# A change to a kernel

A Trainium2 kernel in Tile. Each change is traced through the code before it is run; then its result is given, and at the end why.

## The inputs

From the reference program:

~~~python
D_MODEL = 2048
BATCH = 1
SEQ = 256
DEPTH = 1
D_MIX = D_MODEL
D_FOX = D_MIX // 2
D_HGRN = D_MIX - D_FOX
FOX_HEADS = 8
FOX_HEAD_DIM = D_FOX // FOX_HEADS
HGRN_EXPAND = 128
HGRN_HEADS = D_HGRN // HGRN_EXPAND
HGRN_DV = D_HGRN // HGRN_HEADS
D_FF = 5632
CONV_WIDTH = 3
PLE_DIM = 256
Q_BLOCK = 128
CHUNK = 64
EPS = 1e-6
OFF_FOX_K = D_FOX
OFF_FOX_V = 2 * D_FOX
OFF_FOX_F = 3 * D_FOX
OFF_HG_Q = OFF_FOX_F + FOX_HEADS
OFF_HG_F = OFF_HG_Q + D_HGRN
OFF_HG_I = OFF_HG_F + D_HGRN
OFF_HG_G = OFF_HG_I + D_HGRN
N_IN = OFF_HG_G + D_HGRN
N_MIXERS = 2
GRID_W = 64
NA_HEADS = 16
NA_HEAD_DIM = D_MODEL // NA_HEADS
WIN_H = 8
WIN_W = 16
ML_PROJ_FACTOR = 2
ML_INNER = ML_PROJ_FACTOR * D_MODEL
ML_HEADS = 4
ML_HEAD_DIM = ML_INNER // ML_HEADS
ML_QKV_BLOCK = 4
ML_CONV_K = 4
ML_CHUNK = 64
MLP_HIDDEN = 4 * D_MODEL
RMS_EPS = 1e-6
LN_EPS = 1e-5
_drawn_inputs = setup_inputs
def setup_inputs(seed=0):
    out = dict(first_inputs(seed))
    for name, value in second_inputs(seed + 1).items():
        if name != "x":
            out[name + "_2"] = value
    return out
def setup_inputs(seed=0):
    import zlib
    import numpy as np
    out = dict(_drawn_inputs(seed))
    spreads = {}
    factors = {'g_mix_pre': 3.326,
     'g_hgrn_out': 8.0,
     'g_mix_post': 7.411,
     'g_ffn_pre': 7.154,
     'conv_b': 7.525,
     'g_ffn_post': 8.0,
     'g_ple_in': 8.0,
     'g_ple_post': 8.0,
     'norm_mix_2': 8.0,
     'norm_mlp_2': 13.58,
     'na_q_gain_2': 8.0,
     'na_k_gain_2': 8.0,
     'na_rel_bias_2': 5.902}
    for name, (base, spread) in spreads.items():
        noise = np.random.default_rng([zlib.crc32(name.encode()), seed]).standard_normal(out[name].shape)
        drawn = base * np.exp(spread * noise) if base else spread * noise
        out[name] = __import__('jax').numpy.asarray(drawn.astype(out[name].dtype))
    for name, factor in factors.items():
        out[name] = (out[name] * factor).astype(out[name].dtype)
    return out
~~~

## The kernel

This version passes the check below. Parts that the changes do not touch are left out, as marked.

~~~python
import math
from contextlib import ExitStack
import concourse.bass as bass
import concourse.tile as tile
from concourse import mybir
from concourse._compat import with_exitstack
F32 = mybir.dt.float32
F32R = mybir.dt.float32r
U8 = mybir.dt.uint8
AF = mybir.ActivationFunctionType
ALU = mybir.AluOpType
AX = mybir.AxisListType.X
P = 128
T = 256
D = 2048
KD = D // P
DF = 5632
HID = 8192
N_IN = 7176
# ... lines 20 to 25 stand in the diff
C_QG = C_CB + 88
C_KG = C_QG + 1
C_BF = C_KG + 1
# ... lines 29 to 35 stand in the diff
    nc = tc.nc
    PSUM = bass.MemoryType.PSUM
    cp = ctx.enter_context(tc.tile_pool(name="cp", bufs=1))
    sp = ctx.enter_context(tc.tile_pool(name="sp", bufs=4))
# ... lines 40 to 74 stand in the diff
            t = xp.tile([P, 4, 512], F32R, name="xt")
            out_.append(t)
        return out_
    def xk(tiles, k):
        return tiles[k // 4][:, k % 4, :]
    def put(dst, a, n, src):
# ... lines 81 to 187 stand in the diff
            fg = s1.tile([P, H * T], F32, name="fg")
            q = s1.tile([P, H * T], F32, name="q")
            kk = s1.tile([P, H * T], F32, name="kk")
            cu = s1.tile([P, H * T], F32, name="cu")
# ... lines 192 to 199 stand in the diff
            nc.scalar.activation(t1, t1, AF.Ln, bias=1.0)
            nc.vector.scalar_tensor_tensor(kk, fg, 0.0, t1, ALU.max, ALU.add)
# ... lines 202 to 213 stand in the diff
                    ps = aux.tile([P, 512], F32, name="ps")
                    for j in range(2):
                        o = (2 * hp + j) * T
                        for b in range(2):
                            sl = slice(o + b * P, o + (b + 1) * P)
                            nc.tensor.matmul(ps[:, j * T + b * P:j * T + (b + 1) * P], lhs[:, sl], rhs[:, sl], start=True, stop=True)
                    m = lv[:, li * P:(li + 1) * P]
                    for b, so in ((0, 0), (1, 256)):
                        nc.vector.copy_predicated(S[:, 2 * hp:2 * hp + 2, so:so + P], m.unsqueeze(1).to_broadcast([P, 2, P]),
                                                  ps.rearrange("p (j b t) -> p j b t", j=2, b=2)[:, :, b, :])
            end = blk(cu)[:, :, 63:64]
            E = s1.tile([P, H * T], F32, name="E", bufs=2)
            nc.vector.tensor_sub(blk(E), end.to_broadcast([P, 4 * H, 64]), blk(cu))
# ... lines 227 to 229 left out
            E2 = s1.tile([P, H * T], F32, name="E", bufs=2)
# ... lines 231 to 237 left out
            ps = aux.tile([P, 512], F32, name="ps")
# ... lines 239 to 241 left out
            for li in range(1, 7):
# ... lines 243 to 246 left out
                if b > 1:
                    E = s1.tile([P, H * T], F32, name="E", bufs=2)
# ... lines 249 to 254 left out
                else:
                    E = s1.tile([P, H * T], F32, name="E", bufs=2)
                    nc.scalar.activation(seg(E)[:, :, 1, :], seg(gl)[:, :, 1, :], AF.Exp)
                    nc.scalar.copy(seg(QK)[:, :, 0, :], seg(kk)[:, :, 0, :])
                    nc.vector.tensor_mul(seg(QK)[:, :, 1, :], seg(q)[:, :, 1, :], seg(E)[:, :, 1, :])
                products(QK, QK, li)
            products(kk, q, 7)
            for tt in range(2):
                po = aux.tile([P, 512], F32, name="ps")
                for h in range(H):
                    o, hs = po[:, h * P:(h + 1) * P], slice(h * P, (h + 1) * P)
                    if tt == 0:
                        nc.tensor.matmul(o, S[:, h, 0:P], iv[:, 0, hs], start=True, stop=True)
                    else:
                        nc.tensor.matmul(o, S[:, h, P:2 * P], iv[:, 0, hs], start=True, stop=False)
# ... lines 270 to 276 stand in the diff
                nc.vector.tensor_mul(y3(y), y3(po), r[:, :H].unsqueeze(2).to_broadcast([P, H, P]))
                nc.vector.tensor_mul(y3(y), y3(y), vc[:, C_GH:C_GH + P].unsqueeze(1).to_broadcast([P, H, P]))
                nc.vector.tensor_mul(y, y, sg[:, tt, :])
                pt = aux.tile([P, 512], F32, name="ps")
                for h in range(H):
                    nc.tensor.transpose(pt[:, h * P:(h + 1) * P], y[:, h * P:(h + 1) * P], ident)
                hi = AT[2 + g][:, :, tt * P:(tt + 1) * P]
                nc.scalar.copy(hi, y3(pt))
                nc.vector.tensor_sub(AT[2 + g][:, :, T + tt * P:T + (tt + 1) * P], y3(pt), hi.bitcast(F32))
        vf = s1.tile([P, 2, 1032], F32, name="vf")
        ls = s1.tile([P, 2, 8], F32, name="ls")
        cq = s1.tile([P, 2, 8], F32, name="cq")
# ... lines 289 to 295 stand in the diff
            nc.scalar.activation(t, f, AF.Abs)
            nc.scalar.activation(t, t, AF.Exp, scale=-1.0)
            nc.scalar.activation(t, t, AF.Ln, bias=1.0)
            nc.vector.scalar_tensor_tensor(ls, f, 0.0, t, ALU.min, ALU.subtract)
            ps = aux.tile([P, 512], F32, name="ps")
            nc.tensor.matmul(ps[:, :8], tri, ls[:, 0, :], start=True, stop=True)
            nc.tensor.matmul(ps[:, 8:16], ones, ls[:, 0, :], start=True, stop=False)
            nc.tensor.matmul(ps[:, 8:16], tri, ls[:, 1, :], start=False, stop=True)
            nc.vector.tensor_copy(cq.rearrange("p h n -> p (h n)"), ps[:, :16])
            ps = aux.tile([P, 512], F32, name="ps")
            nc.tensor.matmul(ps[:8, :P], ls[:, 0, :], tri, start=True, stop=True)
            nc.tensor.matmul(ps[:8, P:T], ls[:, 0, :], ones, start=True, stop=False)
            nc.tensor.matmul(ps[:8, P:T], ls[:, 1, :], tri, start=False, stop=True)
            nc.vector.tensor_scalar_mul(cT, ps[:8, :T], -1.0)
# ... lines 310 to 317 stand in the diff
                t = s1.tile([P, 384], F32, name="pr", bufs=2)
                mx = sp.tile([P, 2], F32, name="mx")
                sm = sp.tile([P, 2], F32, name="sm")
                ps = aux.tile([P, 512], F32, name="ps")
                for qt, n, a in ((0, P, 0), (1, T, P)):
                    o = ps[:, a:a + n]
# ... lines 324 to 326 left out
                    nc.vector.scalar_tensor_tensor(s, o, cq[:, qt, hd:hd + 1], cs[:, K_MSK + T - n:K_MSK + T], ALU.add, ALU.add)
                    nc.vector.reduce_max(mx[:, qt:qt + 1], s, axis=AX, negate=True)
                    nc.scalar.activation(s, s, AF.Exp, bias=mx[:, qt:qt + 1], accum_out=sm[:, qt:qt + 1])
# ... lines 330 to 332 left out
                pt = aux.tile([P, 512], F32, name="ps")
                for b in range(3):
                    nc.tensor.transpose(pt[:, b * P:(b + 1) * P], t[:, b * P:(b + 1) * P], ident)
                pT = s1.tile([P, 384], F32, name="pT", bufs=2)
                nc.scalar.copy(pT, pt[:, :384])
                po = aux.tile([P, 512], F32, name="ps")
                hs = slice(hd * P, (hd + 1) * P)
                nc.tensor.matmul(po[:, :P], vf[:, 0, hs], pT[:, :P], start=True, stop=True)
                nc.tensor.matmul(po[:, P:T], vf[:, 0, hs], pT[:, P:T], start=True, stop=False)
                nc.tensor.matmul(po[:, P:T], vf[:, 1, hs], pT[:, T:], start=False, stop=True)
                put(xk(AT, hd), 0, T, po[:, :T])
        hgrn(0)
        hgrn(1)
        fox_vf()
        for hp in range(4):
# ... lines 348 to 477 stand in the diff
                tk = s3.tile([P, 2, 512], F32, name="tk", bufs=1)
                def evac(h, ps, tk=tk):
                    sh = sp.tile([P, 8], F32, name="ss")
                    for a in range(4):
                        j = s3.tile([P, P], F32, name="junk")
                        nc.scalar.activation(j, ps[:, a * P:(a + 1) * P], AF.Square, scale=rs[h][:, :1], accum_out=sh[:, a:a + 1])
                    r = rstd_of(sh[:, :4], 4, 1.0 / P)
# ... lines 485 to 491 stand in the diff
                        for h in range(2):
                            hd = 2 * ap_ + a
                            nc.tensor.transpose(pt[:, a * T + h * P:a * T + (h + 1) * P], tk[:, h, hd * P:(hd + 1) * P], ident)
                    nc.scalar.mul(hT[:, 2 * ap_:2 * ap_ + 2, :].rearrange("p a t -> p (a t)"), pt, vc[:, gcol:gcol + 1])
                qk.append(hT)
            for a in range(4):
                hd = 4 * ch + a
                bt = s3.tile([P, 512], F32, name="bt")
                nc.sync.dma_start(bt, na_bias[hd])
                ps = aux.tile([P, 512], F32, name="ps")
# ... lines 502 to 508 left out
                for qt in range(2):
                    nc.scalar.activation(t[:, qt, :], t[:, qt, :], AF.Exp, bias=mx[:, qt:qt + 1], accum_out=sm[:, qt:qt + 1])
# ... lines 511 to 513 left out
                pt = aux.tile([P, 512], F32, name="ps")
                for kt in range(2):
                    for qt in range(2):
                        nc.tensor.transpose(pt[:, kt * T + qt * P:kt * T + (qt + 1) * P], t[:, qt, kt * P:(kt + 1) * P], ident)
                pT = s3.tile([P, 512], F32, name="pT")
                nc.scalar.copy(pT, pt)
                po = aux.tile([P, 512], F32, name="ps")
                for kt in range(2):
# ... lines 522 to 570 stand in the diff
    i = np.arange(P)
    c[:, K_ID:K_ID + P] = np.eye(P)
# ... lines 573 to 579 stand in the diff
        m[:, n] = (s == t) if b == 0 else (s // (2 * b) == t // (2 * b)) & (s % (2 * b) < b) & (t % (2 * b) >= b)
    return c, m.reshape(P, -1)
def _arrays(inputs):
    import numpy as np
    g = {k: np.asarray(v) for k, v in inputs.items()}
    col = lambda a: a.reshape(-1, P).T
    vec = np.zeros((P, N_VEC), np.float32)
    for c, n in ((C_GIN, "g_mix_pre"), (C_GFFN, "g_ffn_pre"), (C_GPLE, "g_ple_in"), (C_GNA, "norm_mix_2"), (C_GMLP, "norm_mlp_2")):
        vec[:, c:c + KD] = col(g[n][0])
    for j in range(3):
        vec[:, C_CW + j * 88:C_CW + (j + 1) * 88] = col(g["conv_w"][0, j])
    vec[:, C_CB:C_CB + 88] = col(g["conv_b"][0])
    vec[:, C_QG] = g["na_q_gain_2"][0]
    vec[:, C_KG] = g["na_k_gain_2"][0]
    vec[:, C_BF:C_BF + 8] = g["b_fox_f"][0][None, :]
    vec[:, C_GH:C_GH + P] = g["g_hgrn_out"][0][None, :]
    rel = g["na_rel_bias_2"][0]
    t = np.arange(T)
    r, c = t // 64, t % 64
    start = np.clip(c - 8, 0, 48)
    dr = r[None, :] - r[:, None] + 7
    dc = c[None, :] - c[:, None]
    inside = (c[None, :] >= start[:, None]) & (c[None, :] < start[:, None] + 16)
# ... lines 603 to 615 stand in the diff
    from concourse.bass_utils import run_bass_kernel_spmd
    nc = bacc.Bacc("TRN2", target_bir_lowering=False, num_devices=1)
    arrays, args = {}, []
    for name, a in _arrays(inputs).items():
        a = np.ascontiguousarray(a)
        arrays[f"in_{name}"] = a
        args.append(nc.dram_tensor(f"in_{name}", a.shape, mybir.dt.from_np(a.dtype), kind="ExternalInput").ap())
    args.append(nc.dram_tensor("out_h", (T, D), F32, kind="ExternalOutput").ap())
# ... lines 624 to 626 left out
    return r.results[0]["out_h"].reshape(1, T, D)
~~~

## The check

Each version is built for the chip and then run in the instruction-level simulator with its race detector on. The run must end, and the outputs must be finite and agree with the reference within bounds. A version can fail by a data race, a semaphore race, a deadlock, NaN or inf, wrong values, a read of memory that it has not written, or a refusal by the build. The simulator fills memory that was never written with NaN and refuses most reads of bytes that still belong to an earlier tile. Tile gives a tile its slot at its first write; tiles of one tag take their slots in the order in which the code first writes them, while other ready work may be reordered; a deadlock over slots is found when the kernel is built.

## Change 1, to the kernel above

~~~diff
--- before.py
+++ after.py
@@ -20,6 +20,7 @@
 EPS = 1e-6
 NEG = -1e30
 LEVELS = (64, 32, 16, 8, 4, 2, 1, 0)
+H4 = 4 * T
 C_GIN, C_GFFN, C_GPLE, C_GNA, C_GMLP = 0, 16, 32, 48, 64
 C_CW = 80
 C_CB = C_CW + 3 * 88
@@ -29,7 +30,38 @@
 C_GH = C_BF + 8
 N_VEC = C_GH + 128
 K_ID, K_TRI, K_ONE, K_MSK, K_RST = 0, 128, 256, 384, 640
-N_CST = K_RST + 512
+N_CST = K_RST + T
+FFN_PHASES = ((0, 12), (12, 12), (24, 12), (36, 8))
+MLP_PHASES = ((0, 12), (12, 12), (24, 12), (36, 12), (48, 12), (60, 4))
+def _groups():
+    kd = list(range(KD))
+    chunks = [[(c * 512, 512)] for c in range(4)]
+    g = {}
+    a = []
+    for i in range(2):
+        a += [([(5128 + i * 512, 512)], kd), ([(6152 + i * 512, 512)], kd)]
+        a += [([(c + i * 512 + d * T, T)], kd) for c in (4104, 3080) for d in range(2)]
+    a += [([(2048 + c * 344, 344)], kd) for c in range(3)]
+    for i in range(4):
+        a += [([(i * T, T)], kd), ([(1024 + i * T, T)], kd)]
+    g["w_in"] = a
+    g["w_out"] = [(c, list(range(8, 16)) + list(range(8))) for c in chunks]
+    a = [([(0, T), (DF, T)], kd)]
+    for f in range(2, DF // P, 2):
+        a += [([(f * P, T)], kd), ([(DF + f * P, T)], kd)]
+    g["w_up"] = a
+    g["w_down"] = [(c, list(range(f, f + n))) for f, n in FFN_PHASES for c in chunks]
+    g["w_gate"] = [(c, kd) for c in chunks]
+    g["w_proj"] = [(c, [0, 1]) for c in chunks]
+    g["w_qkv"] = [([(w * D + c * 512, 512)], kd) for c in range(4) for w in (2, 0, 1)]
+    g["w_o"] = [(c, kd) for c in chunks]
+    g["w1"] = [([(0, 512)], kd)] + [([(f * P, T)], kd) for f in range(4, HID // P, 2)]
+    g["w2"] = [(c, list(range(f, f + n))) for f, n in MLP_PHASES for c in chunks]
+    return g
+def _blocks(cols, ks):
+    cn = sum(n for _, n in cols)
+    per = 2048 // cn
+    return [(a, min(per, len(ks) - a)) for a in range(0, len(ks), per)], cn
 @with_exitstack
 def kernel_body(ctx: ExitStack, tc: tile.TileContext, x, p_t, w_in, w_out, g_mix_post, w_up, w_down,
                            g_ffn_post, w_gate, w_proj, g_ple_post, w_qkv, w_o, w1, w2, na_bias, vec, cst, lvl, out, stop=99):
@@ -40,35 +72,48 @@
     xp = ctx.enter_context(tc.tile_pool(name="xp", bufs=8))
     rawp = ctx.enter_context(tc.tile_pool(name="rawp", bufs=2))
     wp = ctx.enter_context(tc.tile_pool(name="wp", bufs=6))
-    mm = ctx.enter_context(tc.tile_pool(name="mm", bufs=5, space=PSUM))
-    aux = ctx.enter_context(tc.tile_pool(name="aux", bufs=3, space=PSUM))
+    mm = ctx.enter_context(tc.tile_pool(name="mm", bufs=2, space=PSUM))
+    aux = ctx.enter_context(tc.tile_pool(name="aux", bufs=4, space=PSUM))
     cs = cp.tile([P, N_CST], F32, name="cs")
     vc = cp.tile([P, N_VEC], F32, name="vc")
     lv = cp.tile([P, len(LEVELS) * P], U8, name="lv")
     eps = cp.tile([P, 1], F32, name="eps")
-    nc.sync.dma_start(cs[:, :K_TRI], cst[:, :K_TRI])
-    nc.sync.dma_start(vc, vec)
+    nc.scalar.dma_start(cs[:, :K_TRI], cst[:, :K_TRI])
+    nc.scalar.dma_start(vc[:, :C_CW], vec[:, :C_CW])
     nc.gpsimd.memset(eps, EPS)
     ident = cs[:, K_ID:K_ID + P]
     def high():
         return tc.high_priority(offset=4000)
-    def weights(w, k0, kn, c0, cn):
-        per, sub = 2048 // cn, 1024 // cn
-        for a in range(0, kn, per):
-            n = min(per, kn - a)
-            raw = rawp.tile([P, per, cn], F32, name="raw")
-            r0 = (k0 + a) * P
-            with high():
-                nc.sync.dma_start(raw[:, :n, :], w[r0:r0 + n * P, c0:c0 + cn].rearrange("(k p) c -> p k c", p=P))
-            for b in range(0, n, sub):
-                m = min(sub, n - b)
-                hi = wp.tile([P, sub, cn], F32R, name="hi")
-                lo = wp.tile([P, sub, cn], F32R, name="lo")
+    srcs = {"w_in": w_in, "w_out": w_out, "w_up": w_up, "w_down": w_down, "w_gate": w_gate, "w_proj": w_proj,
+            "w_qkv": w_qkv, "w_o": w_o, "w1": w1, "w2": w2}
+    todo = {k: list(v) for k, v in _groups().items()}
+    at = dict.fromkeys(srcs, 0)
+    def weights(name, hook=None):
+        cols, ks = todo[name].pop(0)
+        blocks, cn = _blocks(cols, ks)
+        offs = []
+        for _, n in blocks:
+            offs.append(at[name])
+            at[name] += P * n * cn
+        def tiles():
+            sub = 1024 // cn
+            for (_, n), o in zip(blocks, offs):
+                raw = rawp.tile([P, 2048], F32, name="raw")
                 with high():
-                    nc.scalar.copy(hi[:, :m, :], raw[:, b:b + m, :])
-                    nc.vector.tensor_sub(lo[:, :m, :], raw[:, b:b + m, :], hi[:, :m, :].bitcast(F32))
-                for j in range(m):
-                    yield hi[:, j, :], lo[:, j, :]
+                    nc.sync.dma_start(raw[:, :n * cn], srcs[name][o:o + P * n * cn].rearrange("(p f) -> p f", p=P))
+                if hook:
+                    hook.pop(0)()
+                for b in range(0, n, sub):
+                    m = min(sub, n - b)
+                    hi = wp.tile([P, 1024], F32R, name="hi")
+                    lo = wp.tile([P, 1024], F32R, name="lo")
+                    src = raw[:, b * cn:(b + m) * cn]
+                    with high():
+                        nc.scalar.copy(hi[:, :m * cn], src)
+                        nc.vector.tensor_sub(lo[:, :m * cn], src, hi[:, :m * cn].bitcast(F32))
+                    for j in range(m):
+                        yield hi[:, j * cn:(j + 1) * cn], lo[:, j * cn:(j + 1) * cn]
+        return tiles()
     def xtiles(n):
         out_ = []
         for _ in range(n):
@@ -81,107 +126,118 @@
         hi = dst[:, a:a + n]
         nc.scalar.copy(hi, src)
         nc.vector.tensor_sub(dst[:, T + a:T + a + n], src, hi.bitcast(F32))
-    def xform(parts, cn, evac):
-        acc = []
-        for _ in range(2):
-            t = mm.tile([P, 512], F32, name="acc")
-            acc.append(t)
-        n = len(parts)
-        for i, (xt, it) in enumerate(parts):
+    def xform(xs, it, cn, evac, lead=0, pre=None):
+        acc = mm.tile([P, 2, 512], F32, name="acc")
+        n = len(xs)
+        ws = {}
+        for i in range(n + lead):
+            if i < n:
+                if pre:
+                    pre(i)
+                ws[i] = next(it)
+            for h, j in ((0, i), (1, i - lead)):
+                if not 0 <= j < n:
+                    continue
+                wh, wl = ws[j]
+                xh, xl = xs[j][:, h * P:(h + 1) * P], xs[j][:, T + h * P:T + (h + 1) * P]
+                o = acc[:, h, :cn]
+                nc.tensor.matmul(o, xh, wh, start=(j == 0), stop=False)
+                nc.tensor.matmul(o, xh, wl, start=False, stop=False)
+                nc.tensor.matmul(o, xl, wh, start=False, stop=(j == n - 1))
+                if j == n - 1:
+                    evac(h, o)
+    def wform(xs, it, evac):
+        acc = mm.tile([P, 2, 512], F32, name="acc")
+        n = len(xs)
+        for i, x_ in enumerate(xs):
             wh, wl = next(it)
-            for h in range(2):
-                xh, xl = xt[:, h * P:(h + 1) * P], xt[:, T + h * P:T + (h + 1) * P]
-                nc.tensor.matmul(acc[h][:, :cn], xh, wh, start=(i == 0), stop=False)
-                nc.tensor.matmul(acc[h][:, :cn], xh, wl, start=False, stop=False)
-                nc.tensor.matmul(acc[h][:, :cn], xl, wh, start=False, stop=(i == n - 1))
-        for h in range(2):
-            evac(h, acc[h][:, :cn])
-    def wform(parts, nf, evac):
-        acc = []
-        for _ in range(nf):
-            t = mm.tile([P, 512], F32, name="acc")
-            acc.append(t)
-        n = len(parts)
-        for i, (xt, it) in enumerate(parts):
-            wh, wl = next(it)
-            for f in range(nf):
-                fs = slice(f * P, (f + 1) * P)
+            for f in range(2):
+                fs, o = slice(f * P, (f + 1) * P), acc[:, f, :]
                 if i == n - 1:
-                    nc.tensor.matmul(acc[f][:, T:], wl[:, fs], xt[:, :T], start=False, stop=False)
-                    nc.tensor.matmul(acc[f], wh[:, fs], xt, start=(n == 1), stop=True)
+                    nc.tensor.matmul(o[:, T:], wl[:, fs], x_[:, :T], start=False, stop=False)
+                    nc.tensor.matmul(o, wh[:, fs], x_, start=False, stop=True)
                 else:
-                    nc.tensor.matmul(acc[f], wh[:, fs], xt, start=(i == 0), stop=False)
-                    nc.tensor.matmul(acc[f][:, T:], wl[:, fs], xt[:, :T], start=False, stop=False)
-        for f in range(nf):
-            evac(f, acc[f])
-    def parts_of(tiles, ks, it):
-        return [(xk(tiles, k), it) for k in ks]
+                    nc.tensor.matmul(o, wh[:, fs], x_, start=(i == 0), stop=False)
+                    nc.tensor.matmul(o[:, T:], wl[:, fs], x_[:, :T], start=False, stop=False)
+        evac(acc)
+    def ktiles(tiles, ks):
+        return [xk(tiles, k) for k in ks]
+    def add_halves(pool, dst, ps):
+        r = pool.tile([P, 2, T], F32, name="right")
+        nc.scalar.copy(r, ps[:, :, T:])
+        nc.vector.tensor_add(dst, ps[:, :, :T], r)
     def rstd_of(ss, n, scale):
         r = sp.tile([P, 16], F32, name="rstd")
         nc.scalar.activation(r[:, :n], ss, AF.Sqrt, scale=scale, bias=eps)
         nc.vector.reciprocal(r[:, :n], r[:, :n])
         return r
-    def sumsq(junkp, dst, src):
+    def sumsq(junkp, dst, src, name="junk"):
         n = src.shape[-1]
-        j = junkp.tile([P, n], F32, name="junk")
+        j = junkp.tile([P, n], F32, name=name)
         nc.scalar.activation(j, src, AF.Square, accum_out=dst)
     def total(ss4):
         t = sp.tile([P, 1], F32, name="tot")
         nc.vector.reduce_sum(t, ss4, axis=AX)
         return t
-    def diag_of(r):
-        d = sp.tile([P, P], F32, name="diag", bufs=2)
-        nc.vector.tensor_scalar_mul(d, ident, r)
-        return d
-    def transpose_in(src, half, diag, gcol, tiles):
-        for g in range(4):
+    def transpose_in(src, half, c, gcol, tiles):
+        ps = aux.tile([P, 512], F32, name="ps")
+        for j in range(4):
+            nc.tensor.transpose(ps[:, j * P:(j + 1) * P], src[:, c * 512 + j * P:c * 512 + (j + 1) * P], ident)
+        a = half * P
+        for j in range(4):
+            k = 4 * c + j
+            dst = xk(tiles, k)
+            hi, gc = dst[:, a:a + P], vc[:, gcol + k:gcol + k + 1]
+            sj = ps[:, j * P:(j + 1) * P]
+            nc.scalar.mul(hi, sj, gc)
+            nc.vector.scalar_tensor_tensor(dst[:, T + a:T + a + P], sj, gc, hi.bitcast(F32), ALU.mult, ALU.subtract)
+    XT = xtiles(4)
+    tri, ones = cs[:, K_TRI:K_TRI + P], cs[:, K_ONE:K_ONE + P]
+    rx = cp.tile([P, 2], F32, name="rx")
+    rrow = cp.tile([P, T], F32, name="rrow")
+    rrowq = cp.tile([P, T], F32, name="rrowq")
+    xin = []
+    for _ in range(2):
+        t = xp.tile([P, D], F32, name="xt")
+        xin.append(t)
+    def load_x(c):
+        for h in range(2):
+            with high():
+                nc.sync.dma_start(xin[h][:, c * 512:(c + 1) * 512], x[h * P:(h + 1) * P, c * 512:(c + 1) * 512])
+    with tc.tile_pool(name="s1", bufs=1) as s1:
+        def load_rest():
+            lf = s1.tile([P, H4], F32, name="E", bufs=2)
+            nc.sync.dma_start(cs[:, K_TRI:], cst[:, K_TRI:])
+            nc.sync.dma_start(vc[:, C_CW:], vec[:, C_CW:])
+            nc.sync.dma_start(lf, lvl)
+            nc.gpsimd.tensor_copy(lv, lf)
+        def enter(i):
+            if i % 4 == 0:
+                for h in range(2):
+                    transpose_in(xin[h], h, i // 4, C_GIN, XT)
+        def in_w(evac):
+            wform(ktiles(XT, range(KD)), weights("w_in"), evac)
+        def in_x(cn, evac, **kw):
+            xform(ktiles(XT, range(KD)), weights("w_in", kw.pop("hook", None)), cn, evac, **kw)
+        def x_stats():
+            for h in range(2):
+                ss = sp.tile([P, 8], F32, name="ss")
+                for c in range(4):
+                    sumsq(s1, ss[:, c:c + 1], xin[h][:, c * 512:(c + 1) * 512], "y")
+                r = rstd_of(total(ss[:, :4]), 1, 1.0 / D)
+                nc.vector.tensor_copy(rx[:, h:h + 1], r[:, :1])
+        def x_rows():
             ps = aux.tile([P, 512], F32, name="ps")
-            for j in range(4):
-                k = 4 * g + j
-                o = ps[:, j * P:(j + 1) * P]
-                if diag is None:
-                    nc.tensor.transpose(o, src[:, k * P:(k + 1) * P], ident)
-                else:
-                    nc.tensor.matmul(o, src[:, k * P:(k + 1) * P], diag, start=True, stop=True)
-            for j in range(4):
-                k = 4 * g + j
-                dst = xk(tiles, k)
-                a = half * P
-                hi, gc = dst[:, a:a + P], vc[:, gcol + k:gcol + k + 1]
-                s = ps[:, j * P:(j + 1) * P]
-                nc.scalar.mul(hi, s, gc)
-                nc.vector.scalar_tensor_tensor(dst[:, T + a:T + a + P], s, gc, hi.bitcast(F32), ALU.mult, ALU.subtract)
-    XT = xtiles(4)
-    with tc.tile_pool(name="s0", bufs=1) as s0:
-        x0 = s0.tile([P, 2, D], F32, name="x0")
-        for h in range(2):
-            for c in range(4):
-                nc.sync.dma_start(x0[:, h, c * 512:(c + 1) * 512], x[h * P:(h + 1) * P, c * 512:(c + 1) * 512])
-        nc.sync.dma_start(cs[:, K_TRI:], cst[:, K_TRI:])
-        lf = s0.tile([P, len(LEVELS) * P], F32, name="lf")
-        nc.sync.dma_start(lf, lvl)
-        nc.gpsimd.tensor_copy(lv, lf)
-        for h in range(2):
-            ss = sp.tile([P, 8], F32, name="ss")
-            for c in range(4):
-                sumsq(s0, ss[:, c:c + 1], x0[:, h, c * 512:(c + 1) * 512])
-            r = rstd_of(total(ss[:, :4]), 1, 1.0 / D)
-            transpose_in(x0[:, h, :], h, diag_of(r[:, :1]), C_GIN, XT)
-    AT = xtiles(4)
-    tri, ones = cs[:, K_TRI:K_TRI + P], cs[:, K_ONE:K_ONE + P]
-    with tc.tile_pool(name="s1", bufs=1) as s1:
-        def in_w(c0, nf, evac):
-            wform(parts_of(XT, range(KD), weights(w_in, 0, KD, c0, nf * P)), nf, evac)
-        def in_x(c0, cn, evac):
-            xform(parts_of(XT, range(KD), weights(w_in, 0, KD, c0, cn)), cn, evac)
-        def both(dst, ps, scale=1.0):
-            r = s1.tile([P, T], F32, name="right", bufs=2)
-            if scale == 1.0:
-                nc.scalar.copy(r, ps[:, T:])
-                nc.vector.tensor_add(dst, ps[:, :T], r)
-            else:
-                nc.scalar.mul(r, ps[:, T:], scale)
-                nc.vector.scalar_tensor_tensor(dst, ps[:, :T], scale, r, ALU.mult, ALU.add)
+            for h in range(2):
+                d = s1.tile([P, P], F32, name="y")
+                nc.vector.tensor_scalar_mul(d, ident, rx[:, h:h + 1])
+                nc.tensor.matmul(ps[:, h * P:(h + 1) * P], ones, d, start=True, stop=True)
+            nc.scalar.copy(rrow, ps[:, :T])
+            nc.scalar.mul(rrowq, ps[:, :T], 128 ** -0.5)
+        def both(dst, ps, row_):
+            add_halves(s1, dst, ps)
+            nc.vector.tensor_mul(dst, dst, row_.unsqueeze(1).to_broadcast([P, 2, T]))
+        AT = xtiles(4)
         def hgrn(g):
             H = 4
             blk = lambda t: t.rearrange("p (n b) -> p n b", b=64)
@@ -192,8 +248,17 @@
             iv = s1.tile([P, 2, 512], F32, name="iv")
             sg = s1.tile([P, 2, 512], F32, name="sg")
             S = s1.tile([P, H, 384], F32, name="S")
+            pair = lambda t, d: t[:, 2 * d * T:2 * (d + 1) * T].rearrange("p (f t) -> p f t", f=2)
+            ev_i = lambda h, ps: nc.scalar.mul(iv[:, h, :], ps, rx[:, h:h + 1])
+            if g == 0:
+                in_x(512, ev_i, pre=enter, hook=[lambda: load_x(1), lambda: load_x(2), lambda: load_x(3), load_rest])
+                x_stats()
+                x_rows()
+            else:
+                in_x(512, ev_i)
+            in_x(512, lambda h, ps: nc.scalar.activation(sg[:, h, :], ps, AF.Silu, scale=rx[:, h:h + 1]))
             for d in range(2):
-                in_w(4104 + g * 512 + d * T, 2, lambda f, ps, d=d: both(fg[:, (2 * d + f) * T:(2 * d + f + 1) * T], ps))
+                in_w(lambda ps, d=d: both(pair(fg, d), ps, rrow))
             t1 = s1.tile([P, H * T], F32, name="E", bufs=2)
             nc.scalar.activation(t1, fg, AF.Abs)
             nc.scalar.activation(t1, t1, AF.Exp, scale=-1.0)
@@ -202,12 +267,10 @@
             nc.scalar.activation(kk, kk, AF.Exp, scale=-1.0)
             gl = fg
             nc.vector.scalar_tensor_tensor(gl, fg, 0.0, t1, ALU.min, ALU.subtract)
-            for a in range(0, H * T, 512):
-                nc.vector.tensor_tensor_scan(cu[:, a:a + 512], cs[:, K_RST:], gl[:, a:a + 512], 0.0, ALU.mult, ALU.add)
+            for a in range(0, H * T, T):
+                nc.vector.tensor_tensor_scan(cu[:, a:a + T], cs[:, K_RST:], gl[:, a:a + T], 0.0, ALU.mult, ALU.add)
             for d in range(2):
-                in_w(3080 + g * 512 + d * T, 2, lambda f, ps, d=d: both(q[:, (2 * d + f) * T:(2 * d + f + 1) * T], ps))
-            in_x(5128 + g * 512, 512, lambda h, ps: nc.scalar.copy(iv[:, h, :], ps))
-            in_x(6152 + g * 512, 512, lambda h, ps: nc.scalar.activation(sg[:, h, :], ps, AF.Silu))
+                in_w(lambda ps, d=d: both(pair(q, d), ps, rrow))
             nc.gpsimd.memset(S, 0.0)
             def products(lhs, rhs, li):
                 for hp in range(2):
@@ -270,7 +333,7 @@
                         nc.tensor.matmul(o, S[:, h, 2 * P:], iv[:, 1, hs], start=False, stop=True)
                 ss = sp.tile([P, 8], F32, name="ss")
                 for h in range(H):
-                    sumsq(s1, ss[:, h:h + 1], po[:, h * P:(h + 1) * P])
+                    sumsq(s1, ss[:, h:h + 1], po[:, h * P:(h + 1) * P], "y")
                 r = rstd_of(ss[:, :H], H, 1.0 / P)
                 y = s1.tile([P, 512], F32, name="y")
                 y3 = lambda t: t.rearrange("p (h d) -> p h d", h=H)
@@ -289,7 +352,7 @@
         cT = s1.tile([8, T], F32, name="cT")
         def fox_vf():
             for c in range(3):
-                in_x(2048 + c * 344, 344, lambda h, ps, c=c: nc.scalar.copy(vf[:, h, c * 344:(c + 1) * 344], ps))
+                in_x(344, lambda h, ps, c=c: nc.scalar.mul(vf[:, h, c * 344:(c + 1) * 344], ps, rx[:, h:h + 1]))
             f = s1.tile([P, 2, 8], F32, name="f8")
             t = s1.tile([P, 2, 8], F32, name="t8")
             nc.vector.tensor_add(f, vf[:, :, 1024:], vc[:, C_BF:C_BF + 8].unsqueeze(1).to_broadcast([P, 2, 8]))
@@ -310,8 +373,8 @@
         def fox(hp):
             q = s1.tile([P, 2, T], F32, name="qf")
             k = s1.tile([P, 2, T], F32, name="kf")
-            in_w(hp * T, 2, lambda f, ps: both(q[:, f, :], ps, 128 ** -0.5))
-            in_w(1024 + hp * T, 2, lambda f, ps: both(k[:, f, :], ps))
+            in_w(lambda ps: both(q, ps, rrowq))
+            in_w(lambda ps: both(k, ps, rrow))
             for j in range(2):
                 hd = 2 * hp + j
                 sel = ident[:8, hd:hd + 1].to_broadcast([8, P])
@@ -348,130 +411,156 @@
             fox(hp)
     rp = ctx.enter_context(tc.tile_pool(name="rp", bufs=1))
     hh = rp.tile([P, 2, D], F32, name="hh")
-    mixp = ExitStack()
-    mp = mixp.enter_context(tc.tile_pool(name="mp", bufs=1))
-    s2 = mixp.enter_context(tc.tile_pool(name="s2", bufs=2))
+    part = ExitStack()
+    mp = part.enter_context(tc.tile_pool(name="mp", bufs=1))
+    s2 = part.enter_context(tc.tile_pool(name="s2", bufs=2))
     mix = mp.tile([P, 2, D], F32, name="mix")
     for h in range(2):
         nc.sync.dma_start(hh[:, h, :], x[h * P:(h + 1) * P, :])
-    def row(g):
-        t = mp.tile([P, D], F32, name="row")
-        nc.sync.dma_start(t, g.partition_broadcast(P))
+    def row(g, c):
+        t = s2.tile([P, 512], F32, name="row")
+        nc.sync.dma_start(t, g[c * 512:(c + 1) * 512].partition_broadcast(P))
         return t
-    def residual(h, ss, nss=None):
-        r = rstd_of(total(ss[h][:, :4]), 1, 1.0 / D)
-        n = sp.tile([P, 8], F32, name="nss")
-        for c in range(4):
-            s = slice(c * 512, (c + 1) * 512)
-            nc.vector.scalar_tensor_tensor(hh[:, h, s], mix[:, h, s], r[:, :1], hh[:, h, s], ALU.mult, ALU.add)
-            sumsq(rp, n[:, c:c + 1], hh[:, h, s])
-        return n
     def new_ss():
         o = []
         for _ in range(2):
             t = sp.tile([P, 8], F32, name="ss")
             o.append(t)
         return o
-    gr = row(g_mix_post)
+    def cols(c):
+        return slice(c * 512, (c + 1) * 512)
+    def add_mix(h, c, r):
+        nc.vector.scalar_tensor_tensor(hh[:, h, cols(c)], mix[:, h, cols(c)], r[:, :1], hh[:, h, cols(c)], ALU.mult, ALU.add)
+    def to_next(h, ss, gcol, tiles, rs, scaled=False):
+        r = rstd_of(total(ss[h][:, :4]), 1, 1.0 / D)
+        n = sp.tile([P, 8], F32, name="nss")
+        for c in range(4):
+            add_mix(h, c, r)
+            sumsq(rp, n[:, c:c + 1], hh[:, h, cols(c)])
+            if not scaled:
+                transpose_in(hh[:, h, :], h, c, gcol, tiles)
+        r = rstd_of(total(n[:, :4]), 1, 1.0 / D)
+        if scaled:
+            for c in range(4):
+                m = mix[:, h, cols(c)]
+                if c % 2:
+                    nc.scalar.mul(m, hh[:, h, cols(c)], r[:, :1])
+                else:
+                    nc.vector.tensor_scalar_mul(m, hh[:, h, cols(c)], r[:, :1])
+                transpose_in(mix[:, h, :], h, c, gcol, tiles)
+        rs.append(r)
+    LEAD = 6
     ss = new_ss()
-    order = list(range(8, 16)) + list(range(8))
+    XT = xtiles(4)
+    rs = []
     for c in range(4):
-        def evac(h, ps, c=c):
-            s = slice(c * 512, (c + 1) * 512)
+        gr = row(g_mix_post, c)
+        def evac(h, ps, c=c, gr=gr):
             sumsq(rp, ss[h][:, c:c + 1], ps)
-            nc.vector.tensor_mul(mix[:, h, s], ps, gr[:, s])
-        ita, itb = weights(w_out, 8, 8, c * 512, 512), weights(w_out, 0, 8, c * 512, 512)
-        xform(parts_of(AT, range(8, 16), ita) + parts_of(AT, range(8), itb), 512, evac)
-    XT = xtiles(4)
-    for h in range(2):
-        n = residual(h, ss)
-        r = rstd_of(total(n[:, :4]), 1, 1.0 / D)
-        transpose_in(hh[:, h, :], h, diag_of(r[:, :1]), C_GFFN, XT)
+            nc.vector.tensor_mul(mix[:, h, cols(c)], ps, gr)
+            if c == 3:
+                to_next(h, ss, C_GFFN, XT, rs, scaled=True)
+        xform(ktiles(AT, list(range(8, 16)) + list(range(8))), weights("w_out"), 512, evac, LEAD if c == 3 else 0)
     def dump():
-        mixp.close()
+        part.close()
         for h in range(2):
             nc.sync.dma_start(out[h * P:(h + 1) * P, :], hh[:, h, :])
     if stop == 1:
         return dump()
-    gr = row(g_ffn_post)
     ss = new_ss()
-    def conv(ps, ft, dst):
-        r = s2.tile([P, T], F32, name="right")
-        u = s2.tile([P, T], F32, name="u")
+    def conv(u, ft, dst):
         cw = lambda j: vc[:, C_CW + j * 88 + ft:C_CW + j * 88 + ft + 1]
-        nc.scalar.copy(r, ps[:, T:])
-        nc.vector.tensor_add(u, ps[:, :T], r)
         nc.scalar.activation(dst, u, AF.Identity, scale=cw(2), bias=vc[:, C_CB + ft:C_CB + ft + 1])
         nc.vector.scalar_tensor_tensor(dst[:, 1:], u[:, :T - 1], cw(1), dst[:, 1:], ALU.mult, ALU.add)
         nc.vector.scalar_tensor_tensor(dst[:, 2:], u[:, :T - 2], cw(0), dst[:, 2:], ALU.mult, ALU.add)
-    phases = ((0, 12), (12, 12), (24, 12), (36, 8))
-    for pi, (f0, fn) in enumerate(phases):
+    def put2(tiles, k, src):
+        d = tiles[k // 4][:, k % 4:k % 4 + 2, :]
+        nc.scalar.copy(d[:, :, :T], src)
+        nc.vector.tensor_sub(d[:, :, T:], src, d[:, :, :T].bitcast(F32))
+    def by_tokens(xs, it, use):
+        tk = s2.tile([P, 2, 512], F32, name="tk", bufs=1)
+        xform(xs, it, 512, lambda h, ps: nc.scalar.copy(tk[:, h, :], ps), lead=LEAD)
+        for i in range(2):
+            pt = aux.tile([P, 512], F32, name="ps")
+            for j in range(2):
+                for h in range(2):
+                    nc.tensor.transpose(pt[:, j * T + h * P:j * T + (h + 1) * P], tk[:, h, (2 * i + j) * P:(2 * i + j + 1) * P], ident)
+            use(i, pt.rearrange("p (j t) -> p j t", j=2))
+    def gated(f, HT, f0):
+        sgt = s2.tile([P, 2, T], F32, name="sgt")
+        def gate(u):
+            for j in range(2):
+                conv(u[:, j, :], f + j, sgt[:, j, :])
+            nc.scalar.activation(sgt, sgt, AF.Silu)
+        def up(u):
+            t = s2.tile([P, 2, T], F32, name="cu")
+            for j in range(2):
+                conv(u[:, j, :], 44 + f + j, t[:, j, :])
+            nc.vector.tensor_mul(t, t, sgt)
+            put2(HT, f - f0, t)
+        if f == 0:
+            by_tokens(ktiles(XT, range(KD)), weights("w_up"), lambda i, u: (gate, up)[i](u))
+        else:
+            for g in (gate, up):
+                def ev(ps, g=g):
+                    u = s2.tile([P, 2, T], F32, name="u")
+                    add_halves(s2, u, ps)
+                    g(u)
+                wform(ktiles(XT, range(KD)), weights("w_up"), ev)
+    for pi, (f0, fn) in enumerate(FFN_PHASES):
         HT = xtiles(fn // 4)
         for f in range(f0, f0 + fn, 2):
-            sgt = s2.tile([P, 2, T], F32, name="sgt")
-            def ev_gate(j, ps, f=f, sgt=sgt):
-                conv(ps, f + j, sgt[:, j, :])
-                nc.scalar.activation(sgt[:, j, :], sgt[:, j, :], AF.Silu)
-            def ev_up(j, ps, f=f, sgt=sgt, HT=HT, f0=f0):
-                t = s2.tile([P, T], F32, name="cu")
-                conv(ps, 44 + f + j, t)
-                nc.vector.tensor_mul(t, t, sgt[:, j, :])
-                put(xk(HT, f + j - f0), 0, T, t)
-            wform(parts_of(XT, range(KD), weights(w_up, 0, KD, f * P, T)), 2, ev_gate)
-            wform(parts_of(XT, range(KD), weights(w_up, 0, KD, DF + f * P, T)), 2, ev_up)
+            gated(f, HT, f0)
+        last = pi == len(FFN_PHASES) - 1
+        if last:
+            XT = xtiles(4)
+            rs = []
         for c in range(4):
+            if last:
+                gr = row(g_ffn_post, c)
             def evac(h, ps, c=c, pi=pi):
-                s = slice(c * 512, (c + 1) * 512)
+                m = mix[:, h, cols(c)]
                 if pi == 0:
-                    nc.scalar.copy(mix[:, h, s], ps)
+                    nc.scalar.copy(m, ps)
                 else:
-                    nc.vector.tensor_add(mix[:, h, s], mix[:, h, s], ps)
-                if pi == len(phases) - 1:
-                    sumsq(rp, ss[h][:, c:c + 1], mix[:, h, s])
-                    nc.vector.tensor_mul(mix[:, h, s], mix[:, h, s], gr[:, s])
-            xform(parts_of(HT, range(fn), weights(w_down, f0, fn, c * 512, 512)), 512, evac)
-    XT = xtiles(4)
-    rs = []
-    for h in range(2):
-        n = residual(h, ss)
-        rs.append(rstd_of(total(n[:, :4]), 1, 1.0 / D))
-        transpose_in(hh[:, h, :], h, None, C_GPLE, XT)
+                    nc.vector.tensor_add(m, m, ps)
+                if last:
+                    sumsq(rp, ss[h][:, c:c + 1], m)
+                    nc.vector.tensor_mul(m, m, gr)
+                    if c == 3:
+                        to_next(h, ss, C_GPLE, XT, rs)
+            xform(ktiles(HT, range(fn)), weights("w_down"), 512, evac, LEAD if last and c == 3 else 0)
     if stop == 2:
         return dump()
-    gr = row(g_ple_post)
     ss = new_ss()
-    pe = s2.tile([P, 2, T], F32, name="pe", bufs=1)
+    pe = s2.tile([P, 2, T], F32, name="tk", bufs=1)
     nc.sync.dma_start(pe, p_t.rearrange("(k p) t -> p k t", p=P))
     PT = s2.tile([P, 2, 512], F32R, name="PT", bufs=1)
     nc.scalar.copy(PT[:, :, :T], pe)
     nc.vector.tensor_sub(PT[:, :, T:], pe, PT[:, :, :T].bitcast(F32))
+    xs, XT, rg, rs = ktiles(XT, range(KD)), xtiles(4), rs, []
     for c in range(4):
-        s = slice(c * 512, (c + 1) * 512)
+        gr = row(g_ple_post, c)
         e = s2.tile([P, 2, 512], F32, name="e", bufs=1)
-        it = weights(w_proj, 0, 2, c * 512, 512)
-        xform([(PT[:, k, :], it) for k in range(2)], 512, lambda h, ps: nc.vector.tensor_copy(e[:, h, :], ps))
-        def evac(h, ps, c=c, s=s, e=e):
+        xform([PT[:, 0, :], PT[:, 1, :]], weights("w_proj"), 512, lambda h, ps: nc.vector.tensor_copy(e[:, h, :], ps))
+        def evac(h, ps, c=c, e=e, gr=gr):
             g = s2.tile([P, 512], F32, name="gate")
-            nc.scalar.activation(g, ps, AF.Sigmoid, scale=rs[h][:, :1])
+            nc.scalar.activation(g, ps, AF.Sigmoid, scale=rg[h][:, :1])
             nc.vector.tensor_mul(g, g, e[:, h, :])
             sumsq(rp, ss[h][:, c:c + 1], g)
-            nc.vector.tensor_mul(mix[:, h, s], g, gr[:, s])
-        xform(parts_of(XT, range(KD), weights(w_gate, 0, KD, c * 512, 512)), 512, evac)
-    XT = xtiles(4)
-    rs = []
-    for h in range(2):
-        n = residual(h, ss)
-        rs.append(rstd_of(total(n[:, :4]), 1, 1.0 / D))
-        transpose_in(hh[:, h, :], h, None, C_GNA, XT)
+            nc.vector.tensor_mul(mix[:, h, cols(c)], g, gr)
+            if c == 3:
+                to_next(h, ss, C_GNA, XT, rs)
+        xform(xs, weights("w_gate"), 512, evac, LEAD if c in (0, 3) else 0)
+    part.close()
     if stop == 3:
         return dump()
-    mixp.close()
     AT = xtiles(4)
     with tc.tile_pool(name="s3", bufs=2) as s3:
         for ch in range(4):
             vv = s3.tile([P, 2, 512], F32, name="vv")
-            xform(parts_of(XT, range(KD), weights(w_qkv, 0, KD, 2 * D + ch * 512, 512)), 512,
-                  lambda h, ps: nc.scalar.mul(vv[:, h, :], ps, rs[h][:, :1]))
+            xform(ktiles(XT, range(KD)), weights("w_qkv"), 512, lambda h, ps: nc.scalar.mul(vv[:, h, :], ps, rs[h][:, :1]),
+                  LEAD if ch == 0 else 0)
             qk = []
             for w, gcol in ((0, C_QG), (1, C_KG)):
                 hT = s3.tile([P, 4, T], F32, name=f"hT{w}", bufs=1)
@@ -485,7 +574,7 @@
                     nc.vector.tensor_scalar_mul(r[:, :4], r[:, :4], rs[h][:, :1])
                     v3 = lambda t: t.rearrange("p (a d) -> p a d", a=4)
                     nc.vector.tensor_mul(v3(tk[:, h, :]), v3(ps), r[:, :4].unsqueeze(2).to_broadcast([P, 4, P]))
-                xform(parts_of(XT, range(KD), weights(w_qkv, 0, KD, w * D + ch * 512, 512)), 512, evac)
+                xform(ktiles(XT, range(KD)), weights("w_qkv"), 512, evac)
                 for ap_ in range(2):
                     pt = aux.tile([P, 512], F32, name="ps")
                     for a in range(2):
@@ -522,49 +611,57 @@
                     nc.tensor.matmul(po[:, :T], vv[:, kt, a * P:(a + 1) * P], pT[:, kt * T:(kt + 1) * T], start=(kt == 0), stop=(kt == 1))
                 put(xk(AT, hd), 0, T, po[:, :T])
     nss = new_ss()
+    XT = xtiles(4)
+    rs = []
     for c in range(4):
         def evac(h, ps, c=c):
-            s = slice(c * 512, (c + 1) * 512)
-            nc.vector.tensor_add(hh[:, h, s], ps, hh[:, h, s])
-            sumsq(rp, nss[h][:, c:c + 1], hh[:, h, s])
-        xform(parts_of(AT, range(KD), weights(w_o, 0, KD, c * 512, 512)), 512, evac)
-    XT = xtiles(4)
-    rs = []
-    for h in range(2):
-        r = rstd_of(total(nss[h][:, :4]), 1, 1.0 / D)
-        nc.vector.tensor_mul(r[:, 1:2], r[:, 0:1], r[:, 0:1])
-        rs.append(r)
-        transpose_in(hh[:, h, :], h, None, C_GMLP, XT)
+            nc.vector.tensor_add(hh[:, h, cols(c)], ps, hh[:, h, cols(c)])
+            transpose_in(hh[:, h, :], h, c, C_GMLP, XT)
+            sumsq(rp, nss[h][:, c:c + 1], hh[:, h, cols(c)])
+            if c == 3:
+                r = rstd_of(total(nss[h][:, :4]), 1, 1.0 / D)
+                nc.vector.tensor_mul(r[:, 1:2], r[:, 0:1], r[:, 0:1])
+                rs.append(r)
+        xform(ktiles(AT, range(KD)), weights("w_o"), 512, evac, LEAD if c == 3 else 0)
     if stop == 4:
         return dump()
-    mp = mixp.enter_context(tc.tile_pool(name="mp2", bufs=1))
-    s2 = mixp.enter_context(tc.tile_pool(name="s4", bufs=2))
+    mp = part.enter_context(tc.tile_pool(name="mp2", bufs=1))
+    s2 = part.enter_context(tc.tile_pool(name="s4", bufs=2))
     mix = mp.tile([P, 2, D], F32, name="mix")
-    NP = 6
-    phases = [(12 * i, min(12, 64 - 12 * i)) for i in range(NP)]
-    for pi, (f0, fn) in enumerate(phases):
+    def square(f, HT, f0):
+        def use(i, u):
+            a = s2.tile([P, 2, T], F32, name="a")
+            nc.scalar.activation(a, u, AF.Relu)
+            nc.vector.tensor_mul(a, a, a)
+            put2(HT, f + 2 * i - f0, a)
+        if f == 0:
+            by_tokens(ktiles(XT, range(KD)), weights("w1"), use)
+        else:
+            def ev(ps):
+                a = s2.tile([P, 2, T], F32, name="u")
+                add_halves(s2, a, ps)
+                nc.vector.scalar_tensor_tensor(a, a, 0.0, a, ALU.max, ALU.mult)
+                put2(HT, f - f0, a)
+            wform(ktiles(XT, range(KD)), weights("w1"), ev)
+    for pi, (f0, fn) in enumerate(MLP_PHASES):
         HT = xtiles(fn // 4)
-        for f in range(f0, f0 + fn, 2):
-            def ev(j, ps, f=f, HT=HT, f0=f0):
-                r = s2.tile([P, T], F32, name="right")
-                a = s2.tile([P, T], F32, name="u")
-                nc.scalar.copy(r, ps[:, T:])
-                nc.vector.tensor_add(a, ps[:, :T], r)
-                nc.vector.scalar_tensor_tensor(a, a, 0.0, a, ALU.max, ALU.mult)
-                put(xk(HT, f + j - f0), 0, T, a)
-            wform(parts_of(XT, range(KD), weights(w1, 0, KD, f * P, T)), 2, ev)
+        for f in [0] * (pi == 0) + list(range(f0 + 4 * (pi == 0), f0 + fn, 2)):
+            square(f, HT, f0)
+        last = pi == len(MLP_PHASES) - 1
         for c in range(4):
             def evac(h, ps, c=c, pi=pi):
-                s = slice(c * 512, (c + 1) * 512)
+                m = mix[:, h, cols(c)]
                 if pi == 0:
-                    nc.scalar.copy(mix[:, h, s], ps)
+                    nc.scalar.copy(m, ps)
                 else:
-                    nc.vector.tensor_add(mix[:, h, s], mix[:, h, s], ps)
-                if pi == NP - 1:
-                    nc.vector.scalar_tensor_tensor(hh[:, h, s], mix[:, h, s], rs[h][:, 1:2], hh[:, h, s], ALU.mult, ALU.add)
-                    nc.sync.dma_start(out[h * P:(h + 1) * P, s], hh[:, h, s])
-            xform(parts_of(HT, range(fn), weights(w2, f0, fn, c * 512, 512)), 512, evac)
-    mixp.close()
+                    nc.vector.tensor_add(m, m, ps)
+                if last:
+                    add_mix(h, c, rs[h][:, 1:2])
+                    nc.sync.dma_start(out[h * P:(h + 1) * P, cols(c)], hh[:, h, cols(c)])
+            xform(ktiles(HT, range(fn)), weights("w2"), 512, evac)
+    part.close()
+_ARGS = ("x", "p_t", "w_in", "w_out", "g_mix_post", "w_up", "w_down", "g_ffn_post", "w_gate", "w_proj", "g_ple_post", "w_qkv",
+         "w_o", "w1", "w2", "na_bias", "vec", "cst", "lvl")
 def _constants():
     import numpy as np
     c = np.zeros((P, N_CST), np.float32)
@@ -573,7 +670,7 @@
     c[:, K_TRI:K_TRI + P] = i[:, None] <= i[None, :]
     c[:, K_ONE:K_ONE + P] = 1.0
     c[:, K_MSK + P:K_MSK + 2 * P] = np.where(i[:, None] >= i[None, :], 0.0, NEG)
-    c[:, K_RST:] = np.arange(512) % 64 != 0
+    c[:, K_RST:] = np.arange(T) % 64 != 0
     m = np.zeros((P, len(LEVELS), P), np.float32)
     s, t = i[:, None], i[None, :]
     for n, b in enumerate(LEVELS):
@@ -603,13 +700,22 @@
     bias = np.where(inside[None], rel[:, dr, np.clip(dc + 15, 0, 30)], np.float32(NEG))
     bias = np.ascontiguousarray(bias.reshape(16, 2, P, T).transpose(0, 2, 1, 3).reshape(16, P, 512))
     cst, lvl = _constants()
-    return {
-        "x": g["x"][0], "p_t": np.ascontiguousarray(g["p"][0, 0].T), "w_in": g["w_in"][0], "w_out": g["w_out"][0],
-        "g_mix_post": g["g_mix_post"][0], "w_up": g["w_up"][0], "w_down": g["w_down"][0], "g_ffn_post": g["g_ffn_post"][0],
-        "w_gate": g["w_ple_gate"][0], "w_proj": g["w_ple_proj"][0], "g_ple_post": g["g_ple_post"][0],
-        "w_qkv": g["na_w_qkv_2"][0], "w_o": g["na_w_o_2"][0], "w1": g["mlp_w1_2"][0], "w2": g["mlp_w2_2"][0],
-        "na_bias": bias, "vec": vec, "cst": cst, "lvl": lvl,
-    }
+    groups = _groups()
+    def packed(w, name):
+        parts = []
+        for cols, ks in groups[name]:
+            for a, n in _blocks(cols, ks)[0]:
+                k = [w[i * P:(i + 1) * P] for i in ks[a:a + n]]
+                b = np.stack([np.concatenate([m[:, c:c + w_] for c, w_ in cols], axis=1) for m in k], axis=1)
+                parts.append(b.reshape(-1))
+        return np.concatenate(parts)
+    src = {"w_in": "w_in", "w_out": "w_out", "w_up": "w_up", "w_down": "w_down", "w_gate": "w_ple_gate", "w_proj": "w_ple_proj",
+           "w_qkv": "na_w_qkv_2", "w_o": "na_w_o_2", "w1": "mlp_w1_2", "w2": "mlp_w2_2"}
+    o = {"x": g["x"][0], "p_t": np.ascontiguousarray(g["p"][0, 0].T), "g_mix_post": g["g_mix_post"][0],
+         "g_ffn_post": g["g_ffn_post"][0], "g_ple_post": g["g_ple_post"][0]}
+    o.update((k, packed(g[n][0], k)) for k, n in src.items())
+    o.update(na_bias=bias, vec=vec, cst=cst, lvl=lvl)
+    return {k: o[k] for k in _ARGS}
 def kernel(**inputs):
     import numpy as np
     import concourse.bacc as bacc
~~~

### Trace

1. Hunks in order.
- Constants: `H4` = 1024, `N_CST` = 640 + 256, phase tables, `_groups`, `_blocks`.
- `mm` 5 to 2 slots, each now `[P, 2, 512]`; `aux` 3 to 4; `cs`, `vc` partly loaded from the scalar queue; `weights` reads packed arrays; `hi`, `lo` are `[P, 1024]`.
- `xform` gains `lead`, `pre`; `wform` gets one `evac`; `add_halves`; `transpose_in` per chunk; `s0` removed; `xin` in tag `xt`; `rx`, `rrow`, `rrowq`, `load_x`, `load_rest`, `x_stats`, `x_rows`; `AT` moved.
- `hgrn`: order i, g, f, q; hooks `load_x(1)`, `load_x(2)`, `load_x(3)`, `load_rest`; scan width `T`.
- `sumsq` junk in tag `y`; `vf`, `q`, `k` scaled after the matmul.
- Post-mix, FFN, PLE: `row` per chunk, `to_next`, `by_tokens`, `gated`, `put2`, earlier `xtiles(4)`, `part`.
- Attention, MLP: new calls, `square`.
- Host: `K_RST` width, `packed`, `_ARGS`.

2. Who writes `xin` before `enter` reads it? The old load of `x0` went with `s0`. The only writer is `load_x(c)`: `nc.sync.dma_start(xin[h][:, c * 512:(c + 1) * 512], ...)`. Its printed calls are the hooks in `in_x(512, ev_i, pre=enter, hook=[lambda: load_x(1), lambda: load_x(2), lambda: load_x(3), load_rest])`. For cn = 512, `per` = 4, so there are four blocks at k = 0, 4, 8, 12 and four hooks.
- i = 0: `pre(0)` runs before `next(it)`; `enter(0)` calls `transpose_in(xin[h], h, 0, C_GIN, XT)`, which reads `src[:, 0:512]`. Then the generator issues block 0 and `load_x(1)` (columns 512:1024).
- i = 4: `enter(4)` reads 512:1024, written by hook 1. Block 1 triggers `load_x(2)`.
- i = 8: reads 1024:1536, written. Block 2 triggers `load_x(3)`.
- i = 12: reads 1536:2048, written. Block 3 triggers `load_rest`.

Is `load_x(0)` called anywhere? Between the definition of `load_x` and `with tc.tile_pool(name="s1", ...)` there is no line; `load_rest`, `enter`, `in_x` and `weights` do not call it. The lines between `AT = xtiles(4)` and the first `in_x` are all printed and only allocate tiles. Columns 0:512 of both `xin` tiles have no writer. The first access to either tile is the transpose at i = 0, a read ahead of any write, and `x_stats` reads the same columns at c = 0. This fault occurs on every schedule.

3. What does that read produce? `nc.tensor.transpose` of unwritten SBUF is the first compute on the activations. If the slot is fresh, it holds NaN, which flows into `XT[0]`, `iv`, `rx` and the whole output. The read itself is of never-written memory and precedes every NaN derived from it. How the builder treats a tile whose first access is a read is not printed, and the Trainium skill does not say.

4. PSUM total. `mm`: 2 slots × 4 KiB = 4 banks; `aux`: 4 banks; 8 in all, as before (5 + 3). Each half `acc[:, h, :]` is 512 fp32, one bank. The Trainium skill, "PSUM — Partial Sum Buffer", says a starting matmul clears the written bits of only the bank holding its output, so `start=(j == 0)` on half 1, issued `lead` = 6 trips later, leaves half 0 intact. In `wform` n = 16 always, so `start=(i == 0)` covers all 512 columns first. `add_halves` takes one PSUM tensor input per vector instruction.

5. Tag `xt`, 8 slots of 8 KiB. Live in part 1: `XT` 4, `xin` 2, then `AT[2]`, `AT[3]` in `hgrn`; `xin` is last read in `x_stats`, before `AT[0]`, `AT[1]` are written in `fox`. In `w_out` at c = 3: `AT` 4 + new `XT` 4 = 8. In the FFN: `XT` 4 + `HT` 3, and the next `HT` waits only on `w_down`, which precedes it. Last phase: `HT` 2 + new `XT` 4, with old `XT` finished. PLE and `w_o`: 4 + 4. No slot cycle shows.

6. `wp` with `lead` = 6. Each `hi` tile holds two k at cn = 512; at trip i, k from i − 6 to i are live, at most 4 tiles of 6 slots. Fits.

7. Early constants. `vc[:, :80]` holds `C_GIN` (0:16), which `enter` reads; `ident` is in `cs[:, :128]`. `ones`, `tri`, `K_RST`, `C_GH`, `lv` come from `load_rest` at i = 12, traced before `x_rows`. `lf` is `[P, 1024]` = 8 × 128, equal to tag `E`'s size. `rx` is written in `x_stats` after the first `in_x` returns, yet `ev_i` reads `rx[:, h:h + 1]` inside that `xform` at j = n − 1. In trace order `nc.scalar.mul(iv[:, h, :], ps, rx[:, h:h + 1])` for g = 0 precedes the `tensor_copy(rx[:, h:h + 1], ...)`. That is a second read of never-written memory, later than step 2 and of the same kind; `iv` for g = 0 would be NaN even with `xin` loaded.

8. Group order against calls. `w_in`: 5128 (i), 6152 (g), 4104 ×2 (f), 3080 ×2 (q), matching `hgrn`; then 344 ×3; then q, k per `hp`. For cn = 344: `per` = 5, blocks 5, 5, 5, 1, 1720 ≤ 2048; `sub` = 2, 688 ≤ 1024. `w_up` first group joins gate and up columns, cn = 512, and `by_tokens` hands i = 0 to `gate`, i = 1 to `up`. `w1`: f = 0 covers tiles 0 to 3, then 4, 6, 8, 10. `w_qkv` order 2, 0, 1 agrees. `packed` stacks to `[P, n, cn]`, matching `(p f) -> p f`.

9. Remaining reads. At f = 0 `conv` reads `u` from PSUM with `dst` in SBUF, one PSUM input. `rstd` tag, 4 slots: in PLE `rg` 2 plus `to_next`; half 0 takes two slots while `rg[1]` is live, total within 4. `put2` indices are even, so k % 4 is 0 or 2. `part.close()` twice under `stop == 3` is not the default path. The SBUF total cannot be formed with tiles left out.

10. Weighing. The certain fault met first is a read of `xin[h][:, 0:512]` with no `load_x(0)`; the read of `rx` before `x_stats` follows, equally certain. Both are reads of unwritten memory, before any NaN reaches an output. The forecast is a failure by a read of never-written memory, with NaN as the alternative report.

Verdict before the run: it reads memory that it has not written, or goes out of bounds (chance of passing: 3 in 100).

### Result

The version read memory that it had not written, or went out of bounds.

~~~text
RuntimeError: Attempt to read data for sbuf tensor xt_90 (id: 17) accessed memory that's uninitialized
~~~

## Trying a fix

Step 2 found it: the uninitialized `xt_90` is likely an `xin` tile of tag `xt`, since nothing calls `load_x(0)`. Step 7 found the same slip on `rx`. The repair must supply that call, and trace `x_stats` after `load_x(3)` but before `ev_i`: in the fourth hook.

~~~diff
--- before.py
+++ after.py
@@ -205,4 +205,5 @@
             with high():
                 nc.sync.dma_start(xin[h][:, c * 512:(c + 1) * 512], x[h * P:(h + 1) * P, c * 512:(c + 1) * 512])
+    load_x(0)
     with tc.tile_pool(name="s1", bufs=1) as s1:
         def load_rest():
@@ -252,6 +253,5 @@
             ev_i = lambda h, ps: nc.scalar.mul(iv[:, h, :], ps, rx[:, h:h + 1])
             if g == 0:
-                in_x(512, ev_i, pre=enter, hook=[lambda: load_x(1), lambda: load_x(2), lambda: load_x(3), load_rest])
-                x_stats()
+                in_x(512, ev_i, pre=enter, hook=[lambda: load_x(1), lambda: load_x(2), lambda: load_x(3), lambda: (load_rest(), x_stats())])
                 x_rows()
             else:
~~~

All four chunks of `xin` now have a writer before `enter` reads them, and `rx` is written at i = 12, before the evacuations at i = 15. Slots of `xt` stay at `XT` 4, `xin` 2, `AT` 2, and `x_stats` takes tag `y` while nothing else holds it. The hook count stays four. The long rewritten tail has not yet run, so a second fault could show; passing is likelier than not. Chance of passing: 77 in 100.

The patched version passed the check.

The run confirms the two hunks together; the patched version was not run on a chip. They cure the missing write of `xin` columns 0:512 and trace `rx` before `ev_i` reads it. Neither hunk was tested alone; that the second is needed too rests on the code. No part of the change is given up: the hooks and `pre=enter` stay. `x_stats` could also have been traced in `ev_i` at h = 0.

## Why change 1 failed

The check decides the case: here a read of SBUF bytes that nothing has written was refused. Before the change, the `for c in range(4)` loop loaded all four chunks of `x0` ahead of any read. The scale was protected too: it was applied in `transpose_in` through `diag_of(r[:, :1])`, and `iv` was filled by a plain `nc.scalar.copy`.

The code settles that a chip would be harmed too: 512 of the 2048 input columns would be leftover SBUF contents, feeding `XT[0]` and `rx`.

The trace in hindsight. Step 2 decided the case, and step 7 found the read of `rx` before `x_stats`. The patched version removes that ordering, though this fault was not run on its own. Going by the result, the simulator would refuse that read too, before the NaN in `iv` that step 7 forecasts. The result settles the doubt in step 3: the build accepted a tile whose first access in the code is a read, and the simulator refused a read of the unwritten bytes rather than passing NaN on. The message does not say whether it was the transpose's read or that of `x_stats`. Step 9 left the SBUF total open because tiles were left out; the build did not refuse for space. The slot counts in steps 4 to 6 agree with the passing run of the patched version, which keeps those lines.

To carry over. When a load is split into chunks issued from hooks or callbacks inside a matmul loop, list the chunk indices actually called and check that each chunk, the first included, is written before the code that reads it. When a scale moves into an evacuation callback, check that the code writing the scale is traced before the callback fires.
